# A change to a kernel

A Trainium2 kernel in Tile. Each change is traced through the code before it is run; then its result is given, and at the end why.

## The inputs

From the reference program:

~~~python
D_MODEL = 1024
BATCH = 1
SEQ = 1024
DEPTH = 1
CTX_LEN = 256
GRID_W = 64
HEAD_DIM = 64
GQA_HEADS = 8
GQA_KV_HEADS = 2
GQA_GROUP = GQA_HEADS // GQA_KV_HEADS
DIFF_HEADS = 4
DIFF_V_DIM = 2 * HEAD_DIM
MIX_WIDTH = GQA_HEADS * HEAD_DIM + DIFF_HEADS * DIFF_V_DIM
A_Q_COLS = GQA_HEADS * HEAD_DIM
A_KV_COLS = GQA_KV_HEADS * HEAD_DIM
B_QK_COLS = DIFF_HEADS * 2 * HEAD_DIM
B_V_COLS = DIFF_HEADS * DIFF_V_DIM
QKV_COLS = A_Q_COLS + 2 * A_KV_COLS + 2 * B_QK_COLS + B_V_COLS
Q_BLOCK = 128
ROPE_THETA = 10000.0
N_EXPERTS = 32
TOP_K = 4
D_FF = D_MODEL
SWIGLU_ALPHA = 1.702
SWIGLU_LIMIT = 7.0
EXPERT_BLOCK = 128
N_MOD = 6
EPS = 1e-6
kernel_name = 'hybrid_gqa_diffattn_moe_dit_layer'
_drawn_inputs = setup_inputs
def setup_inputs(seed: int = 0) -> dict:
    key = jax.random.key(seed)
    ks = jax.random.split(key, 21)
    f32 = jnp.float32
    nrm = lambda k, shape, s: jax.random.normal(k, shape, f32) * s
    return {
        'x': nrm(ks[0], (BATCH, SEQ, D_MODEL), 1.0),
        'c': nrm(ks[1], (BATCH, D_MODEL), 1.0),
        'ctx': nrm(ks[2], (BATCH, CTX_LEN, D_MODEL), 1.0),
        'c_ctx': nrm(ks[3], (D_MODEL,), 1.0),
        'w_ada': nrm(ks[4], (DEPTH, D_MODEL, N_MOD * D_MODEL), 0.5 * D_MODEL ** -0.5),
        'b_ada': nrm(ks[5], (DEPTH, N_MOD * D_MODEL), 0.02),
        'g_attn': 1.0 + nrm(ks[6], (DEPTH, D_MODEL), 0.05),
        'w_qkv': nrm(ks[7], (DEPTH, D_MODEL, QKV_COLS), D_MODEL ** -0.5),
        'gqa_q_norm': 1.0 + nrm(ks[8], (DEPTH, HEAD_DIM), 0.05),
        'gqa_k_norm': 1.0 + nrm(ks[9], (DEPTH, HEAD_DIM), 0.05),
        'diff_lambda': nrm(ks[10], (DEPTH, 4, HEAD_DIM), 0.1),
        'diff_subln': 1.0 + nrm(ks[11], (DEPTH, DIFF_V_DIM), 0.05),
        'w_o': nrm(ks[12], (DEPTH, MIX_WIDTH, D_MODEL), MIX_WIDTH ** -0.5),
        'g_ffn': 1.0 + nrm(ks[13], (DEPTH, D_MODEL), 0.05),
        'w_router': nrm(ks[14], (DEPTH, D_MODEL, N_EXPERTS), D_MODEL ** -0.5),
        'b_router': nrm(ks[15], (DEPTH, N_EXPERTS), 0.01),
        'w_in': nrm(ks[16], (DEPTH, N_EXPERTS, D_MODEL, 2 * D_FF), D_MODEL ** -0.5),
        'b_in': nrm(ks[17], (DEPTH, N_EXPERTS, 2 * D_FF), 0.02),
        'w_out': nrm(ks[18], (DEPTH, N_EXPERTS, D_FF, D_MODEL), D_FF ** -0.5),
        'b_out': nrm(ks[19], (DEPTH, N_EXPERTS, D_MODEL), 0.02),
        'g_final': 1.0 + nrm(ks[20], (D_MODEL,), 0.05),
    }
def setup_inputs(seed=0):
    import zlib
    import numpy as np
    out = dict(_drawn_inputs(seed))
    spreads = {}
    factors = {'g_attn': 5.981,
     'gqa_q_norm': 8.0,
     'gqa_k_norm': 8.0,
     'diff_lambda': 3.655,
     'diff_subln': 3.831,
     'b_router': 21.079,
     'b_in': 23.407,
     'b_out': 29.661,
     'g_ffn': 3.292}
    for name, (base, spread) in spreads.items():
        noise = np.random.default_rng([zlib.crc32(name.encode()), seed]).standard_normal(out[name].shape)
        drawn = base * np.exp(spread * noise) if base else spread * noise
        out[name] = __import__('jax').numpy.asarray(drawn.astype(out[name].dtype))
    for name, factor in factors.items():
        out[name] = (out[name] * factor).astype(out[name].dtype)
    return out
~~~

## The kernel

This version passes the check below. Parts that the changes do not touch are left out, as marked.

~~~python
import math
from contextlib import ExitStack
import concourse.bass as bass
import concourse.tile as tile
from concourse import mybir
from concourse.bass import ds
from concourse._compat import with_exitstack
F32 = mybir.dt.float32
F32R = mybir.dt.float32r
BF = mybir.dt.bfloat16
I32 = mybir.dt.int32
U32 = mybir.dt.uint32
# ... lines 13 to 17 left out
D = 1024
# ... lines 19 to 35 left out
class K:
# ... lines 37 to 61 left out
    def split(self, hi, lo, src):
        self.nc.scalar.activation(hi, src, AF.Copy)
# ... lines 64 to 89 left out
    def stage_a(self):
        nc, I, tc = self.nc, self.I, self.tc
        with ExitStack() as ctx:
# ... lines 93 to 127 left out
            def to_cols(t):
                with self.ahead('cols'):
# ... lines 130 to 132 left out
                    if t % 3:
                        nc.scalar.activation(xT[t], pt, AF.Copy)
# ... lines 135 to 149 left out
            def ada_steps(b):
# ... lines 151 to 155 left out
                def step(k):
# ... lines 157 to 163 left out
                    if k == 6:
                        ba.append(bias_rows(b))
# ... lines 166 to 178 left out
            def wload(ci, ks):
                with self.ahead(('w', ci)):
                    kind, c0, n, _ = chunks[ci]
                    res = []
                    for k in ks:
# ... lines 184 to 187 left out
                        nc.scalar.activation(wh[:, :n], w[:, :n], AF.Copy)
                        (nc.gpsimd if ci == 4 else nc.vector).tensor_tensor(
                            wl[:, :n], w[:, :n], wh[:, :n].bitcast(F32), op=OP.subtract)
                        res.append((wh[:, :n], wl[:, :n]))
# ... lines 192 to 231 left out
            for i, n in enumerate(("q", "k")):
                gc = sp.tile([128, 8, 64], F32, name=f"gc{n}")
                gs = sp.tile([128, 8, 64], F32, name=f"gs{n}")
                nc.gpsimd.tensor_mul(gc, tabs["rope_c"], gb[:, i:i + 1, :].to_broadcast([128, 8, 64]))
# ... lines 236 to 238 left out
                for a in range(2):
                    for h in range(2):
                        nc.gpsimd.tensor_mul(gv[:, :, a, h, :], tv[:, :, a, h, :],
                                             sw[:, a, 1 - h, None, :].rearrange("p o f -> p o f").to_broadcast([128, 8, 16]))
                gt[n] = (gc, gs)
            gt["b"] = (tabs["rope_c"], tabs["rope_s"])
            def rope(dst, src, t, which, nh):
# ... lines 246 to 250 left out
                nc.vector.tensor_mul(o3, x3, c[:, t:t + 1, :].to_broadcast([128, nh, 64]))
# ... lines 252 to 254 left out
                for b in range(2):
                    nc.vector.tensor_mul(t5[:, :, :, b, :], x5[:, :, :, 1 - b, :],
                                         s4[:, None, :, b, :].to_broadcast([128, nh, 2, 16]))
# ... lines 258 to 271 left out
            def finish(kind, t, p):
                with self.ahead(('fin', kind)):
# ... lines 274 to 281 left out
                    elif kind == "kava":
# ... lines 283 to 286 left out
                        else:
                            nc.vector.tensor_mul(k3, p[:, :128].rearrange("p (h d) -> p h d", d=64),
                                                 gb[:, 1:2, :].to_broadcast([128, 2, 64]))
                        nc.vector.tensor_mul(k3, k3, y[:, :, None].to_broadcast([128, 2, 64]))
                        nc.scalar.activation(o[:, 128:256], p[:, 128:256], AF.Copy)
# ... lines 292 to 295 left out
                        later.append((step + 3, prep))
                    elif kind == "vb":
                        nc.scalar.activation(o, p, AF.Copy)
                        store(self.vbd[r0:r0 + 128, :], o)
                    elif kind == "qb":
                        rope(o, p, t, "b", 8)
                        store(self.qd[t * 128:t * 128 + 128, 512:], o)
                    elif kind == "qa":
# ... lines 304 to 306 left out
                        nc.vector.tensor_mul(o3, o3, y[:, :, None].to_broadcast([128, 8, 64]))
                        if t == 0:
# ... lines 309 to 311 left out
                            later.append((step + 3, prep))
# ... lines 313 to 338 left out
            for b in (1, 2):
                for h in range(2):
                    for k in range(8):
                        extra.append(lambda b=b, h=h, k=k: ada_sum(b, h, k))
# ... lines 343 to 347 left out
            for ci, (kind, _, _, tiles) in enumerate(chunks):
                nxt = []
                for i, t in enumerate(tiles):
# ... lines 351 to 363 left out
                    if kind in ("qb", "vb"):
                        for _ in range(2):
                            if extra:
                                extra.pop(0)()
                                if len(extra) % 8 == 0:
                                    n = 3 - len(extra) // 8
                                    later.append((step + 1, lambda n=n: ada_row(1 + n // 2, n % 2)))
# ... lines 371 to 383 left out
    def hilo(self, dst, src):
        s3 = src.rearrange("p (h d) -> p h d", d=64)
        self.nc.scalar.activation(dst[:, :, 0, :].bitcast(F32R), s3, AF.Copy)
# ... lines 387 to 396 left out
    def qprep(self, qs, bank, Q, src):
        nc = self.nc
        self.hilo(qs, src)
        for g in range(2):
# ... lines 401 to 403 left out
            nc.scalar.activation(Q[0:64, 0, 4 * g:4 * g + 4, :], p[0:64, :4], AF.Copy)
# ... lines 405 to 407 left out
    def stage_c(self):
        nc, I, tc = self.nc, self.I, self.tc
        with ExitStack() as ctx:
# ... lines 411 to 499 left out
            for u in range(U + 2):
# ... lines 501 to 522 left out
                with self.ahead(('tpv', u < 32)):
                    for g in range(5):
                        w = tw[4 * g:4 * g + 4]
                        if w:
# ... lines 527 to 529 left out
                            nc.scalar.activation(PT[u - 1][:, 4 * g:4 * g + len(w), :], p[:, :len(w)], AF.Copy)
# ... lines 531 to 538 left out
                with self.ahead(('post', u < 34)):
                    if 0 <= u - 2 < 32:
                        nc.vector.tensor_copy(self.mixT[:, i2, t2 * 128:t2 * 128 + 128], pv)
                    elif u - 2 >= 32:
                        ot, sso = OT[t2]
                        nc.scalar.activation(ot[:, i2, :], pv, AF.Copy)
# ... lines 545 to 587 left out
    def norm(self, ot, sso, ml):
# ... lines 589 to 597 left out
        nc.gpsimd.tensor_tensor(ot, ot, self.sg[:, None, :].to_broadcast([128, 4, 128]), op=OP.mult)
    def to_mix(self, p, o, t):
        for h in range(4):
            self.nc.tensor.transpose(p[:, h, :], o[:, h, :], self.ident)
        self.nc.scalar.activation(self.mixT[:, 4:8, t * 128:t * 128 + 128], p[:, :4], AF.Copy)
# ... lines 603 to 605 left out
    def stage_d(self):
        nc, I, tc = self.nc, self.I, self.tc
        with ExitStack() as ctx:
# ... lines 609 to 612 left out
            for j in range(2):
                self.wo.append(self.rt.tile([128, 2, D], F32, name="woc", tag="rout", bufs=2))
# ... lines 615 to 626 left out
            for k in range(8):
# ... lines 628 to 630 left out
                wo.append((wh, wl))
# ... lines 632 to 669 left out
            def shift_logits():
# ... lines 671 to 676 left out
                for k in range(8):
                    nc.tensor.matmul(p[:, 32:64], bc[:, k:k + 1].to_broadcast([128, 128]), wr[:, k, :],
                                     start=k == 0, stop=k == 7)
                nc.vector.tensor_add(cb, p[:, 32:64], br)
            def part_a(t):
# ... lines 682 to 698 left out
                for c in parts:
                    nc.vector.tensor_mul(x1[:, c], pf[:, c], gt1[:, c])
                    nc.vector.tensor_add(x1[:, c], x1[:, c], xr[:, c])
                    sums.append(sp.tile([128, 1], F32, name="s2", tag="s2", bufs=4))
# ... lines 703 to 719 left out
            def main_lists(M4, pos, rec):
# ... lines 721 to 727 left out
                nc.vector.tensor_tensor(V, M4[:, :, None, :].to_broadcast([128, 4, 2, 32]),
                                        val[:, :, :, None].to_broadcast([128, 4, 2, 32]), op=OP.mult)
# ... lines 730 to 744 left out
                late.append(group)
# ... lines 746 to 748 left out
            def part_b(t):
# ... lines 750 to 754 left out
                nc.scalar.activation(ht, pt, AF.Copy)
# ... lines 756 to 778 left out
                nc.vector.tensor_copy(rec[:, :, 0], tok[:, t:t + 1].to_broadcast([128, 4]))
                M4 = sp.tile([128, 4, 32], F32, name="M4", tag="M4", bufs=2)
                nc.vector.tensor_tensor(M4, io4, ixf[:, :, None].to_broadcast([128, 4, 32]), op=OP.is_equal)
# ... lines 782 to 788 left out
                nc.vector.tensor_mul(Mp, M4, pr[:, None, :32].to_broadcast([128, 4, 32]))
# ... lines 790 to 796 left out
                for k in range(4):
# ... lines 798 to 804 left out
                    scat.append(i)
            for t in range(NT):
# ... lines 807 to 809 left out
                if t == NT - 1:
                    early.append(early_lists())
                    for k in range(2, 2 + 4):
                        w = self.ri.tile([128, 2048], F32, name="rin", tag="rin", bufs=8)
                        nc.sync.dma_start(w, rows(I["w_in"], k * 128 * 2048, 128, 2048))
                        self.first.append(w)
# ... lines 816 to 823 left out
                if t == 5:
                    self.first = []
                    for k in range(2):
                        w = self.rt.tile([128, 2 * D], F32, name="rin0", tag="rout", bufs=2)
                        nc.sync.dma_start(w, rows(I["w_in"], k * 128 * 2048, 128, 2048))
                        self.first.append(w)
# ... lines 830 to 858 left out
    def biases(self, sp):
# ... lines 860 to 866 left out
        for c in range(2):
# ... lines 868 to 876 left out
            b = self.bias[:, 768 * c:768 * c + 768]
            nc.scalar.activation(b, raw, AF.Copy)
            for h in (1, 3):
                q = slice(32 * h, 32 * h + 32)
                nc.vector.tensor_sub(b[q, :], raw[q, :], b[q, :].bitcast(F32))
        for h in range(4):
            q = slice(32 * h, 32 * h + 32)
            nc.vector.tensor_copy(self.selm[q, h // 2, :], self.ident[q, q])
    def stage_e(self):
        nc, I, tc = self.nc, self.I, self.tc
        ep = self.ep
        win, wout = I["w_in"], I["w_out"]
        NE = 32
        with ExitStack() as ctx:
            sp = self.pool("e1", ctx=ctx)
            ps = self.pool("eps", space=PSUM, ctx=ctx)
            ctx.enter_context(tc.manual_schedule())
            RAW_IN, RAW_OUT, XG, XT, ACT, H, L, Y, HL = {}, {}, {}, {}, {}, {}, {}, {}, {}
            VAL = {}
            nrin = [len(self.first) - 2]
            NW = 5
            def rin():
                nrin[0] += 1
                if nrin[0] % 9 >= 8:
                    return sp.tile([128, 2048], F32, name="rin", tag="rinx", bufs=1)
                return self.ri.tile([128, 2048], F32, name="rin", tag="rin", bufs=8)
            def load_in(e, ks=range(8), eng=nc.sync):
                RAW_IN.setdefault(e, list(self.first) if e == 0 else [])
                for k in ks:
                    w = rin()
                    eng.dma_start(w, rows(win, (e * 1024 + k * 128) * 2048, 128, 2048))
                    RAW_IN[e].append(w)
            def load_out(e, cs=range(4), eng=nc.sync):
                R = RAW_OUT.setdefault(e, [None] * 4)
                for c in cs:
                    if e == NE - 1:
                        w = rin()
                    else:
                        w = (self.rt if c < 2 else sp).tile([128, 2048], F32, name="rout", tag="rout", bufs=2)
                    eng.dma_start(w.rearrange("p (k n) -> p k n", k=2),
                                  bass.AP(tensor=wout.tensor, offset=wout.offset + (e * 1024 + c * 256) * 1024,
                                          ap=[[1024, 128], [128 * 1024, 2], [1, 1024]]))
                    R[c] = w
            def gather(e):
                gather_main(e)
                gather_left(e)
            def gather_main(e):
                xg = self.xg0 if e == 0 else sp.tile([128, D], F32, name="xg", tag="xg", bufs=1)
                if e > 0:
                    nc.gpsimd.indirect_dma_start(
                        out=xg, out_offset=None, in_=self.h2d[:, :],
                        in_offset=bass.IndirectOffsetOnAxis(ap=self.im[:, e:e + 1], axis=0))
                XG[e] = [xg]
            def gather_left(e):
                xl = sp.tile([128, 2, 256], F32, name="xgl", tag="xgl", bufs=1)
                for u in range(2):
                    nc.gpsimd.indirect_dma_start(
                        out=xl[:, u, :], out_offset=None, in_=self.h2d.rearrange("t (j d) -> (t j) d", j=4),
                        in_offset=bass.IndirectOffsetOnAxis(ap=self.il[:, u, e:e + 1], axis=0))
                XG[e].append(xl)
            def left_lists():
                LL = sp.tile([32, 64, 2], F32, name="LL", tag="xc", bufs=1)
                nc.sync.dma_start(LL, self.lst.rearrange("(e s) c -> e s c", e=32)[:, 128:192, :])
                jc = sp.tile([128, 1], F32, name="jc")
                for j in range(4):
                    nc.vector.memset(jc[32 * j:32 * j + 32, :], float(j))
                cp = sp.tile([32, 4, 128], F32, name="cp", tag="lnl", bufs=1)
                for u in range(2):
                    for c in range(2):
                        nc.vector.tensor_copy(cp[:, 2 * u + c, :].rearrange("p (j s) -> p j s", j=4),
                                              LL[:, None, 32 * u:32 + 32 * u, c].to_broadcast([32, 4, 32]))
                return cp, jc
            def left_lists2(cp, jc):
                p = ring()[:, :128].rearrange("p (k e) -> p k e", k=4)
                for k in range(4):
                    nc.tensor.transpose(p[:, k, :], cp[:, k, :], self.ident[:32, :32])
                for u in range(2):
                    nc.vector.tensor_scalar(self.il[:, u, :], p[:, 2 * u, :], 4.0, jc, op0=OP.mult, op1=OP.add)
                    nc.vector.tensor_copy(self.gl[:, u, :], p[:, 2 * u + 1, :])
            def sel(e, q, n=128):
                return self.selm[:, q, e:e + 1].to_broadcast([128, n])
            def ring():
                return ps.tile([128, 512], F32, name="r", tag="r", bufs=2)
            def blank():
                p = ring()
                nc.scalar.activation(p, zero.to_broadcast([128, 512]), AF.Copy)
                return p
            def columns(e, g):
                xg = XG[e][0]
                xl = XG[e][1] if g == 2 else None
                if g == 0:
                    x = self.ap.tile([128, 16, 128], F32R, name="xt", tag="Q0" if e else "kSa")
                    XT[e] = x[:, 0:8], x[:, 8:16], sp.tile([128, 4, 128], F32, name="xc", tag="xc", bufs=1)
                xh, xlo, xc = XT[e]
                p = ring()
                for i in range(4):
                    src = xg[:, 512 * g + 128 * i:512 * g + 128 * i + 128] if g < 2 else \
                        xl[:, i // 2, 128 * (i % 2):128 * (i % 2) + 128]
                    nc.tensor.transpose(p[:, 128 * i:128 * i + 128], src, self.ident)
                p3 = p.rearrange("p (k q) -> p k q", k=4)
                if g < 2:
                    nc.scalar.activation(xh[:, 4 * g:4 * g + 4], p3, AF.Copy)
                    nc.vector.tensor_sub(xlo[:, 4 * g:4 * g + 4], p3, xh[:, 4 * g:4 * g + 4].bitcast(F32))
                else:
                    nc.scalar.activation(xc, p3, AF.Copy)
                    XG.pop(e)
            def split_w(src):
                h = sp.tile([128, 1024], F32R, name="wh", tag="wh", bufs=NW)
                l = sp.tile([128, 1024], F32R, name="wl", tag="wl", bufs=NW)
                nc.scalar.activation(h, src, AF.Copy)
                nc.vector.tensor_tensor(l, src, h.bitcast(F32), op=OP.subtract)
                return h, l
            def in_split(e, i):
                k, h = divmod(i, 2)
                HL["in", e, i] = split_w(RAW_IN[e][k][:, 1024 * h:1024 * h + 1024])
            def out_split(e, k):
                HL["out", e, k] = split_w(RAW_OUT[e][k // 2][:, 1024 * (k % 2):1024 * (k % 2) + 1024])
            def in_mm(e, i):
                k, h = divmod(i, 2)
                if i == 0:
                    H[e] = ps.tile([128, 2048], F32, name="H", tag="H", bufs=1)
                for b in (2 * i, 2 * i + 1) if i < 2 else ():
                    c = 512 * b if b < 3 else 0
                    nc.tensor.matmul(H[e][:, 512 * b:512 * b + 512], sel(e, b // 3), self.bias[:, c:c + 512],
                                     start=True, stop=False)
                wh, wl = HL.pop(("in", e, i))
                xh, xlo, _ = XT[e]
                for b in range(2):
                    c = slice(512 * b, 512 * b + 512)
                    self.mm3(H[e][:, 1024 * h + 512 * b:1024 * h + 512 * b + 512], xh[:, k, :], xlo[:, k, :],
                             wh[:, c], wl[:, c], False, k == 7)
# ... lines 1008 to 1014 stand in the diff
                ls = L[e]
                VAL[e] = nc.tensor.value_load(self.cnt[0:1, e:e + 1], min_val=0, max_val=1024)
                def unit(u):
                    for f in range(4):
                        o = ls[u][32 * f:32 * f + 32, :]
                        for g in range(2):
                            c = 1024 * g + 256 * f
                            q, c = divmod(c, 1536)
                            nc.tensor.matmul(o[:, 256 * g:256 * g + 256], sel(e, q, 32).bitcast(F32),
                                             self.bias[:, c:c + 256].bitcast(F32), start=g == 0, stop=False,
                                             tile_position=(0, 32 * f))
                    for k in range(8):
                        j, h = divmod(k, 2)
                        for f in range(4):
                            w = RAW_IN[e][k].rearrange("p (g c) -> p g c", g=2)[:, :, 256 * f:256 * f + 256]
                            nc.tensor.matmul(ls[u][32 * f:32 * f + 32, :],
                                             xc[:, 2 * u + h, 32 * j:32 * j + 32], w,
# ... lines 1032 to 1038 stand in the diff
                nc.vector.tensor_scalar(gm, H[e][:, :1024], 7.0, None, op0=OP.min)
                nc.scalar.activation(gm, gm, AF.Gelu_apprx_sigmoid)
                nc.vector.tensor_scalar(ln, H[e][:, 1024:], 7.0, -7.0, op0=OP.min, op1=OP.max)
                A[e] = [gm, ln]
            def act_l(e):
                gm = sp.tile([128, 2, 256], F32, name="gal", tag="gal", bufs=1)
                ln = sp.tile([128, 2, 256], F32, name="lnl", tag="lnl", bufs=1)
                for u in range(2):
                    nc.vector.tensor_scalar(gm[:, u], L[e][u][:, :256], 7.0, None, op0=OP.min)
                    nc.vector.tensor_scalar(ln[:, u], L[e][u][:, 256:], 7.0, -7.0, op0=OP.min, op1=OP.max)
                nc.scalar.activation(gm, gm, AF.Gelu_apprx_sigmoid)
                AL[e] = [gm, ln]
            def act_b(e):
                gm, ln, gl, ll = A[e] + AL[e]
                nc.vector.scalar_tensor_tensor(gm, ln, 1.0, gm, op0=OP.add, op1=OP.mult)
                nc.vector.scalar_tensor_tensor(gl.rearrange("p u c -> p (u c)"), ll.rearrange("p u c -> p (u c)"), 1.0,
                                               gl.rearrange("p u c -> p (u c)"), op0=OP.add, op1=OP.mult)
            def act_cols(e, g):
                gm, gl = A[e][0], AL[e][0]
                if g == 0:
                    x = self.ap.tile([128, 16, 128], F32R, name="at", tag="kSa" if e < NE - 1 else "Q0")
                    ACT[e] = (x[:, 0:8], x[:, 8:16],
                              sp.tile([128, 4, 128], F32, name="ac", tag="ac", bufs=1))
                ah, al, ac = ACT[e]
                p = ring()
                for i in range(4):
                    src = gm[:, 512 * g + 128 * i:512 * g + 128 * i + 128] if g < 2 else \
                        gl[:, i // 2, 128 * (i % 2):128 * (i % 2) + 128]
                    nc.tensor.transpose(p[:, 128 * i:128 * i + 128], src, self.ident)
                p3 = p.rearrange("p (k q) -> p k q", k=4)
                if g < 2:
                    nc.scalar.activation(ah[:, 4 * g:4 * g + 4], p3, AF.Copy)
                    nc.vector.tensor_sub(al[:, 4 * g:4 * g + 4], p3, ah[:, 4 * g:4 * g + 4].bitcast(F32))
                else:
                    nc.scalar.activation(ac, p3, AF.Copy)
                    A.pop(e)
            def out_mm(e, k):
                if k == 0:
                    Y[e] = [ps.tile([128, 512], F32, name="y", tag="y", bufs=2) for _ in range(2)]
                    for b in range(2):
                        nc.tensor.matmul(Y[e][b], sel(e, 1), self.bias[:, 512 + 512 * b:1024 + 512 * b],
                                         start=True, stop=False)
                wh, wl = HL.pop(("out", e, k))
                ah, al, _ = ACT[e]
                for b in range(2):
                    c = slice(512 * b, 512 * b + 512)
                    self.mm3(Y[e][b], ah[:, k, :], al[:, k, :], wh[:, c], wl[:, c], False, k == 7)
            def left_out(e):
                ac = ACT[e][2]
                p = Y[e][2]
                def unit(u):
                    for j in range(4):
                        nc.tensor.matmul(p[32 * j:32 * j + 32, 256 * u:256 * u + 256],
                                         sel(e, 1, 32).bitcast(F32),
                                         self.bias[:, 512 + 256 * j:768 + 256 * j].bitcast(F32),
                                         start=True, stop=False, tile_position=(0, 32 * j))
                    for k in range(8):
                        jj, h = divmod(k, 2)
                        for j in range(4):
                            nc.tensor.matmul(p[32 * j:32 * j + 32, 256 * u:256 * u + 256],
                                             ac[:, 2 * u + h, 32 * jj:32 * jj + 32],
                                             RAW_OUT[e][k // 2][:, 1024 * (k % 2) + 256 * j:1024 * (k % 2) + 256 * j + 256],
                                             start=False, stop=k == 7, tile_position=(0, 32 * j))
                beyond(e, unit)
            def result(e):
                y0, y1, yl = Y.pop(e)
                o = sp.tile([128, D], F32, name="o", tag="o", bufs=1)
                for b, y in enumerate((y0, y1)):
                    c = slice(512 * b, 512 * b + 512)
                    nc.vector.scalar_tensor_tensor(o[:, c], y, self.gm[:, e:e + 1], self.gt2[:, c],
                                                   op0=OP.mult, op1=OP.mult)
                ol = sp.tile([128, 2, 256], F32, name="ol", tag="ol", bufs=1)
                for u in range(2):
                    nc.vector.scalar_tensor_tensor(ol[:, u], yl[:, 256 * u:256 * u + 256], self.gl[:, u, e:e + 1],
                                                   self.gt2l, op0=OP.mult, op1=OP.mult)
                sc = [nc.gpsimd.indirect_dma_start(
                    out=self.acc[:, :], out_offset=bass.IndirectOffsetOnAxis(ap=self.im[:, e:e + 1], axis=0),
                    in_=o, in_offset=None, compute_op=OP.add)]
                for u in range(2):
                    nc.gpsimd.memset(spacer, 0.0)
                    i = nc.gpsimd.indirect_dma_start(
                        out=self.acc.rearrange("t (j d) -> (t j) d", j=4),
                        out_offset=bass.IndirectOffsetOnAxis(ap=self.il[:, u, e:e + 1], axis=0),
                        in_=ol[:, u, :], in_offset=None, compute_op=OP.add)
                    for x in sc:
                        tc.declare_no_dep(i.ins, x.ins, reason="an expert's tokens are distinct, and so are the dummies")
                    sc.append(i)
            spacer = sp.tile([1, 1], F32, name="spacer")
            zero = sp.tile([128, 1], F32, name="zero")
            nc.vector.memset(zero, 0.0)
            gather_main(0)
            load_in(0, range(6, 8), nc.gpsimd)
            gather_main(1)
            load_in(1, range(2), nc.gpsimd)
            seq = []
            for e in range(NE + 1):
                if e < NE:
                    seq += [("in", e, i) for i in range(16)]
                if e > 0:
                    seq += [("out", e - 1, k) for k in range(8)]
            done = [0, 0]
            def split_ahead(used=0):
                done[1] += used
                while done[0] < min(len(seq), done[1] + NW):
                    kind, e, i = seq[done[0]]
                    if e not in (RAW_IN if kind == "in" else RAW_OUT):
                        break
                    (in_split if kind == "in" else out_split)(e, i)
                    done[0] += 1
            columns(0, 0)
            split_ahead()
            columns(0, 1)
            for e in range(NE + 1):
                if 0 < e < NE - 1:
                    gather(e + 1)
                for i in range(16 if e < NE else 0):
                    in_mm(e, i)
                    if e > 0 or i < 13:
                        split_ahead(1)
                    else:
                        done[1] += 1
                    if i == RI and e > 1:
                        result(e - 2)
                    if i in ACI and e > 0:
                        act_cols(e - 1, ACI.index(i))
                    if i == 0 and e == 0:
                        LLS = left_lists()
                    if i == 2 and e == 0:
                        left_lists2(*LLS)
                        gather_left(0)
                        load_out(0, range(2, 4), nc.gpsimd)
                    if i in (9, 10) and e == 0:
                        columns(1, i - 9)
                    if i == 11 and e == 0:
                        columns(0, 2)
# ... lines 1174 to 1184 stand in the diff
                    load_out(e)
                if e == 0:
                    load_out(0, range(2))
# ... lines 1188 to 1195 stand in the diff
                    if e < NE:
                        if k in COLS and e + 1 < NE:
                            columns(e + 1, COLS.index(k))
                        if k == (KAB if e < NE - 1 else 3):
                            act_b(e)
                        if e == NE - 1 and k in (5, 6, 7):
                            act_cols(e, (5, 6, 7).index(k))
                    if k == KB:
                        Y[e - 1].append(blank())
                if e == 0:
                    act_b(e)
                if e > 0:
                    left_out(e - 1)
                    if e < NE:
                        if e < NE - 1:
                            load_out(e)
                        split_ahead()
            result(NE - 1)
    def overflow(self):
        nc, I, tc = self.nc, self.I, self.tc
        with ExitStack() as ctx:
            sp = self.pool("o1", ctx=ctx)
            ps = self.pool("ops", space=PSUM, ctx=ctx)
            one = sp.tile([1, 128], F32, name="one1")
            nc.vector.memset(one, 1.0)
            n = nc.values_load(self.on[0:1, 0:1], min_val=0, max_val=32)
            with tc.For_i(0, n, 1) as i:
                ev = nc.values_load(self.oe[0:1, ds(i, 1)], min_val=0, max_val=31, engines=[mybir.EngineType.SP])
                rv = nc.values_load(self.orow[0:1, ds(i, 1)], min_val=0, max_val=32 * SLOTS - 128,
                                    engines=[mybir.EngineType.SP])
                ll = sp.tile([128, 2], F32, name="oll")
                nc.sync.dma_start(ll, self.lst[ds(rv, 128), :])
                b = sp.tile([1, 3072], F32, name="ob")
                nc.sync.dma_start(b[:, :2048], I["b_in"][0, ds(ev, 1), :])
                nc.sync.dma_start(b[:, 2048:], I["b_out"][0, ds(ev, 1), :])
                ix = sp.tile([128, 1], I32, name="oix")
                nc.vector.tensor_copy(ix, ll[:, 0:1])
                xg = sp.tile([128, D], F32, name="oxg")
                nc.gpsimd.indirect_dma_start(out=xg, out_offset=None, in_=self.h2d[:, :],
                                             in_offset=bass.IndirectOffsetOnAxis(ap=ix[:, 0:1], axis=0))
                def cols(src):
                    c = sp.tile([128, 8, 128], F32, name="oc", tag="oc", bufs=2)
                    for g in range(2):
                        p = ps.tile([128, 4, 128], F32, name="oT", tag="oT", bufs=2)
                        for k in range(4):
                            s = 128 * (4 * g + k)
                            nc.tensor.transpose(p[:, k, :], src[:, s:s + 128], self.ident)
                        nc.scalar.activation(c[:, 4 * g:4 * g + 4, :], p, AF.Copy)
                    return c
                xc = cols(xg)
                H = ps.tile([128, 2048], F32, name="oH")
                for j in range(4):
                    nc.tensor.matmul(H[:, 512 * j:512 * j + 512], one, b[:, 512 * j:512 * j + 512], start=True, stop=False)
                for k in range(8):
                    w = sp.tile([128, 2048], F32, name="ow", tag="ow", bufs=4)
                    nc.sync.dma_start(w, I["w_in"][0, ds(ev, 1), 128 * k:128 * k + 128, :].rearrange("o p n -> (o p) n"))
                    for j in range(4):
                        nc.tensor.matmul(H[:, 512 * j:512 * j + 512], xc[:, k, :], w[:, 512 * j:512 * j + 512],
                                         start=False, stop=k == 7)
                gm = sp.tile([128, D], F32, name="ogm")
                sg = sp.tile([128, D], F32, name="osg")
                ln = sp.tile([128, D], F32, name="oln")
                nc.vector.tensor_scalar(gm, H[:, :1024], 7.0, None, op0=OP.min)
                nc.scalar.activation(sg, gm, AF.Sigmoid, scale=1.702)
                nc.vector.tensor_scalar(ln, H[:, 1024:], 7.0, -7.0, op0=OP.min, op1=OP.max)
                nc.vector.tensor_mul(sg, gm, sg)
                nc.vector.scalar_tensor_tensor(gm, ln, 1.0, sg, op0=OP.add, op1=OP.mult)
                ac = cols(gm)
                y = ps.tile([128, 1024], F32, name="oy")
                for j in range(2):
                    nc.tensor.matmul(y[:, 512 * j:512 * j + 512], one, b[:, 2048 + 512 * j:2560 + 512 * j],
                                     start=True, stop=False)
                for k in range(8):
                    w = sp.tile([128, 2048], F32, name="ow", tag="ow", bufs=4)
                    nc.sync.dma_start(w[:, :1024], I["w_out"][0, ds(ev, 1), 128 * k:128 * k + 128, :].rearrange("o p n -> (o p) n"))
                    for j in range(2):
                        nc.tensor.matmul(y[:, 512 * j:512 * j + 512], ac[:, k, :], w[:, 512 * j:512 * j + 512],
                                         start=False, stop=k == 7)
                o = sp.tile([128, D], F32, name="oo")
                nc.vector.scalar_tensor_tensor(o, y, ll[:, 1:2], self.gt2, op0=OP.mult, op1=OP.mult)
                nc.gpsimd.indirect_dma_start(out=self.acc[:, :],
                                             out_offset=bass.IndirectOffsetOnAxis(ap=ix[:, 0:1], axis=0),
                                             in_=o, in_offset=None, compute_op=OP.add)
    def final(self):
        nc, I = self.nc, self.I
        with ExitStack() as ctx:
            sp = self.pool("f1", ctx=ctx)
            gf = sp.tile([128, D], F32, name="gfin")
            nc.sync.dma_start(gf, bcast_row(I["g_final"], 0, D))
            out = self.out.rearrange("o t d -> (o t) d")
            y = []
            for t in range(NT):
                y.append(sp.tile([128, D], F32, name="y", tag="y", bufs=8))
# ... lines 1289 to 1299 left out
def layer(ctx, tc, I, out, dbg=None, stages="acdef"):
# ... lines 1301 to 1321 left out
    with ExitStack() as mctx:
# ... lines 1323 to 1326 left out
        with tc.using_default_side("right"):
            k.rt = k.pool("ring")
# ... lines 1329 to 1366 left out
~~~

## The check

Each version is built for the chip and then run in the instruction-level simulator with its race detector on. The run must end, and the outputs must be finite and agree with the reference within bounds. A version can fail by a data race, a semaphore race, a deadlock, NaN or inf, wrong values, a read of memory that it has not written, or a refusal by the build. The simulator fills memory that was never written with NaN and refuses most reads of bytes that still belong to an earlier tile. Tile gives a tile its slot at its first write; tiles of one tag take their slots in the order in which the code first writes them, while other ready work may be reordered; a deadlock over slots is found when the kernel is built.

## Change 1, to the kernel above

~~~diff
--- before.py
+++ after.py
@@ -1008,7 +1008,7 @@
             def beyond(e, unit):
                 with tc.If(VAL[e] > 128):
                     unit(0)
-                    with tc.If(VAL[e] > 160):
+                    with tc.If(VAL[e] > 160, preferred_fallthrough_block=False):
                         unit(1)
             def left_in(e):
                 xc = XT[e][2]
@@ -1032,7 +1032,7 @@
                                              start=False, stop=k == 7, tile_position=(0, 32 * f))
                 beyond(e, unit)
             A, AL = {}, {}
-            COLS, KB, ACI, RI, LB, KAB = (1, 3, 4), 5, (3, 5, 7), 1, 11, 6
+            COLS, KB, ACI, RI, LB, LI, KAB = (1, 3, 4), 5, (3, 5, 7), 1, 11, 13, 6
             def act_a(e):
                 gm = sp.tile([128, D], F32, name="ga", tag="ga", bufs=1)
                 ln = sp.tile([128, D], F32, name="ln", tag="ln", bufs=1)
@@ -1174,11 +1174,16 @@
                         gather_left(1)
                     if i == LB:
                         L[e] = [blank(), blank()]
+                    if i == LI and e > 0:
+                        left_in(e)
+                    if i == LI + 1 and e > 0:
+                        act_l(e)
                 if e == NE:
                     result(e - 2)
                 if e < NE:
                     act_a(e)
-                    left_in(e)
+                    if e == 0:
+                        left_in(0)
                 if e + 1 < NE:
                     load_in(e + 1, range(8) if e else range(2, 8))
                 if e == NE - 1:
@@ -1188,8 +1193,6 @@
                     act_l(0)
                     split_ahead()
                     columns(1, 2)
-                elif e < NE:
-                    act_l(e)
                 for k in range(8 if e > 0 else 0):
                     out_mm(e - 1, k)
                     split_ahead(1)
~~~

### Trace

1. The diff, hunk by hunk.
- Hunk 1: the inner `tc.If(VAL[e] > 160)` in `beyond` gains `preferred_fallthrough_block=False`. It touches no buffer.
- Hunk 2: adds the constant `LI = 13`.
- Hunk 3: for e > 0, `left_in(e)` moves from after `act_a(e)` to trip i = 13 of the `in_mm` loop, and `act_l(e)` is called at i = 14. For e = 0 `left_in(0)` stays. Touched: PSUM tag `r` (`L[e]`, bufs=2), tags `xc`, `rin`, `rinx`, `gal`, `lnl`, the dict `AL`, `VAL[e]`, and the open groups in `H`.
- Hunk 4: removes the old `act_l(e)` after `load_in(e + 1)`.

2. Hunk 1. By its name the keyword chooses which branch falls through. The condition and bodies are unchanged. The Trainium skill does not say anything on this argument, and its signature is not printed, so no fault follows from the printed lines.

3. Does everything `left_in(e)` reads exist at i = 13?
- `L[e] = [blank(), blank()]` is set at `i == LB`, 11, which is before 13.
- `XT[e][2]` is written by `columns(e, 2)`. For e = 1 that is `columns(1, 2)` in iteration 0. For e ≥ 2 it is k = 4 of the previous iteration's out loop (`COLS.index(4)` = 2). For e = 31 the guard `e + 1 < NE` holds in iteration 30.
- `RAW_IN[e][k]`, k = 0..7, comes from `load_in(e + 1, ...)` one iteration earlier. For e = 1, k = 0, 1 are loaded before the loop and `range(2, 8)` in iteration 0.
- `self.cnt` and `self.bias` come from earlier stages.
- At e = NE the loop has `range(0)`, so `left_in(32)` is never called. `left_out(31)` finds `VAL[31]` set in iteration 31.
All inputs are written first.

4. Ring `r`, two slots, for a middle iteration such as e = 5.
- i = 3, 5, 7: `act_cols(4, g)` takes one tile each, released after the copy and, for g < 2, the subtraction.
- The `yl` tile `Y[3][2]` is read by `result(3)` at i = 1. The one for expert 4 is allocated only at `k == KB` later in this iteration.
- i = 11: two blanks take both slots.
- i = 13 accumulates into them, and i = 14 `act_l` reads them for the last time.
- The next `ring()` is `columns(6, 0)` at k = 1 of the out loop.
No ring allocation lies between i = 11 and i = 14, and the slots come free earlier than before. In iteration 0 `columns(0, 2)` at i = 11 precedes the blanks as printed, and that path is unchanged.

5. Tags `gal` and `lnl`, bufs=1. Can the write at i = 14 wait on a reader placed later?
- `gal` of expert e−1 is last read by `act_cols(e - 1, 2)` at i = 7 of iteration e.
- `lnl` of expert e−1 is last read by `act_b(e - 1)` in iteration e−1. The tile `cp` on `lnl` ends at `left_lists2`, i = 2 of e = 0.
- `AL[e]` is keyed by expert, so `act_cols(e - 1, g)` never picks up the new tile.
- For e = 31, `act_b(31)` at k = 3 and `act_cols(31, ·)` at k = 5, 6, 7 follow i = 14.
Every reader stands before the new writer in program order, so there is no slot cycle.

6. PSUM written-bits. `left_in` now runs while the four groups in `H[e]` are open: opened at i = 0, 1 with `start=True`, closed at i = 14, 15. The Trainium skill, page "PSUM — Partial Sum Buffer", states that a first matmul clears the bits over its own 2 KiB bank and written quadrants only. `H` is [128, 2048] fp32, four banks, `r` takes two, and `y` takes two, eight in all as before. The `start=g == 0` matmuls hit `ls[u]`, a live `r` tile in a bank apart from `H`. Within `ls[u]`, each quadrant f has g = 0 clearing the bank and writing columns 0–255, g = 1 overwriting 256–511 with the bit clear, then k = 0..7 accumulating. The bits of `H` survive, and `in_mm(e, 14)` adds as intended.

7. The neighbours on each engine. On TensorE: `in_mm(e, 13)`, the `value_load`, the `If` block, then `in_mm(e, 14)`. The block is scheduled as one unit. Besides `self.cnt`, `self.bias` and `self.selm` from earlier stages, its inputs are the blanks (ScalarE, i = 11), `xc` and the raw weight DMAs, none of which depends on anything after i = 13. `split_ahead(1)` at i = 13 runs before `left_in` and writes the `wh`/`wl` slot freed by `in_mm(e, 13)`, which precedes the block. On VectorE, `act_l` waits for the block's matmuls, with the split subtraction of i = 14 ahead of it. That subtraction waits on `in_mm(e, 14)`, which waits only on the block and on splits issued earlier. Later splits queue behind `act_l` and feed later matmuls. This lengthens a chain without closing it.

8. Bank conflicts. `act_l` reads the `r` banks on VectorE while TensorE runs `in_mm(e, 15)` into `H` columns 1024–2047, other banks. ScalarE's Gelu works on `gm` in SBUF. The reads of `L[e][u]` follow the blank writes and the conditional matmuls through tile dependencies. When `VAL[e]` ≤ 128 the matmuls are skipped and the zeros from `blank()` are read, which are written bytes.

9. Weight slots `rin` (8) and `rinx` (1). Before, the last reader of `RAW_IN[e][k]` was `left_in(e)` just ahead of `load_in(e + 1)`. Now `left_in` is at i = 13. The last splits of expert e run five ahead: after `in_mm(e, 10)` the window reaches ("in", e, 15), so they are all issued by i = 10. For e > 0 every reader precedes `load_in(e + 1)`, and at e = 31 `load_out(31)` through `rin()`. Slots free earlier and the allocation order is unchanged. Tag `xc` is likewise released before `columns(e + 1, 0)` allocates the next.

10. Hunk 4. The `if e == 0:` branch keeps `act_l(0)` after `left_in(0)`. For 1 ≤ e ≤ 31 `act_l(e)` runs exactly once at i = 14, ahead of `act_b(e)` at k = 6 or 3. The waits that left with the old call, on the block and on the `gal`/`lnl` slots, reappear at the new one. No tile, shape or operand is new, so the space is the same.

11. Weighing. No fault follows from the printed lines. The riskiest new access is the `start=g == 0` matmul into `ls[u]` amid the open `H` groups, closed by `ring()` giving `L[e]` its own banks. The next is the `gal` write at i = 14, closed by `act_cols(e - 1, ACI.index(i))` ending at i = 7. The remaining doubt lies in the new keyword and in placing the conditional block inside the accumulation. The forecast is a pass.

Verdict before the run: it passes the check (chance of passing: 85 in 100).

### Result

The version passed the check.

## Why change 1 passed

A near version read memory that it had not written, or went out of bounds:

~~~text
RuntimeError: Attempt to read data for psum tensor r_10569 (id: 686) accessed memory that's potentially conflicting with
  - r_10511 (line 959, id: 684)
~~~

From that version to this one:

~~~diff
--- before.py
+++ after.py
@@ -958,4 +958,8 @@
             def ring():
                 return ps.tile([128, 512], F32, name="r", tag="r", bufs=2)
+            def blank():
+                p = ring()
+                nc.scalar.activation(p, zero.to_broadcast([128, 512]), AF.Copy)
+                return p
             def columns(e, g):
                 xg = XG[e][0]
@@ -1009,5 +1013,5 @@
             def left_in(e):
                 xc = XT[e][2]
-                ls = L[e] = [ring(), ring()]
+                ls = L[e]
                 VAL[e] = nc.tensor.value_load(self.cnt[0:1, e:e + 1], min_val=0, max_val=1024)
                 def unit(u):
@@ -1029,5 +1033,5 @@
                 beyond(e, unit)
             A, AL = {}, {}
-            COLS, ACI, RI, LI, KAB = (1, 3, 4), (3, 5, 7), 1, 13, 6
+            COLS, KB, ACI, RI, LB, LI, KAB = (1, 3, 4), 5, (3, 5, 7), 1, 11, 13, 6
             def act_a(e):
                 gm = sp.tile([128, D], F32, name="ga", tag="ga", bufs=1)
@@ -1082,6 +1086,5 @@
             def left_out(e):
                 ac = ACT[e][2]
-                p = ring()
-                Y[e].append(p)
+                p = Y[e][2]
                 def unit(u):
                     for j in range(4):
@@ -1122,4 +1125,6 @@
                     sc.append(i)
             spacer = sp.tile([1, 1], F32, name="spacer")
+            zero = sp.tile([128, 1], F32, name="zero")
+            nc.vector.memset(zero, 0.0)
             gather_main(0)
             load_in(0, range(6, 8), nc.gpsimd)
@@ -1168,4 +1173,6 @@
                         columns(0, 2)
                         gather_left(1)
+                    if i == LB:
+                        L[e] = [blank(), blank()]
                     if i == LI and e > 0:
                         left_in(e)
@@ -1175,7 +1182,7 @@
                     result(e - 2)
                 if e < NE:
+                    act_a(e)
                     if e == 0:
                         left_in(0)
-                    act_a(e)
                 if e + 1 < NE:
                     load_in(e + 1, range(8) if e else range(2, 8))
@@ -1197,4 +1204,6 @@
                         if e == NE - 1 and k in (5, 6, 7):
                             act_cols(e, (5, 6, 7).index(k))
+                    if k == KB:
+                        Y[e - 1].append(blank())
                 if e == 0:
                     act_b(e)
~~~

The most exposed place is the unconditional read of PSUM tiles whose matmuls are conditional. `act_l` reads `L[e][u]` for u = 0 and 1, and `result` reads `yl[:, 256 * u:256 * u + 256]`, while `beyond` runs `unit(0)` only for `VAL[e] > 128` and `unit(1)` only for `VAL[e] > 160`. By the code, a skipped unit writes nothing. By the check's rule, most reads of bytes still belonging to an earlier tile are refused.

`L[e] = [blank(), blank()]` at `i == LB` (11) closes it: ScalarE writes zeros over all 512 columns before `left_in` at i = 13 and the moved `act_l` at i = 14. No other `ring()` call falls between, so no other `r` tile needs either slot of `L[e]` before that read. `Y[e - 1].append(blank())` does the same for `yl`.

The near version had `ls = L[e] = [ring(), ring()]` and `p = ring()`, written only inside the `If`. A read of `r_10569` met bytes of the earlier `r_10511`, as follows from the code when a unit is skipped. The message names only tiles called `r`; the reader is likely `act_l` or `result`.

Where a unit runs, its first matmuls overwrite the zeros: the Trainium skill, page "PSUM — Partial Sum Buffer", states that a first matmul clears the written-bits of its bank and quadrants. Behaviour on the chip: not run.

The trace in hindsight. The forecast was right. Step 8 decided it, "the zeros from `blank()` are read", with step 3 placing the blanks at i = 11. Step 11 ranked the open `H` groups and `gal` above this read, which is what the near version broke.

Step 9's count of the splits is right: after `in_mm(e, 10)` the window reaches ("in", e, 15). Its last sentence, on `xc`, fails for e = 0: `columns(1, 0)` calls `sp.tile` for that tag at i = 9, before `left_in(0)` reads expert 0's tile. Nothing breaks, since the slot is taken at the first write, in `columns(1, 2)`, which stands after `left_in(0)`.

Step 2 rested on the unprinted signature of `preferred_fallthrough_block`, step 3 on left-out writes of `self.cnt`. The pass settles that the builder accepts the keyword and the block amid the accumulation.

To carry over. When moving a conditional block of matmuls or the read that follows it, check that an unconditional write covers every byte of the PSUM tile that is read on the skipped path, before that read, and that any other tile of the same tag first written between that write and the last read finds a free slot or holds up nothing that this last read waits for.
